# A change to a kernel

A Trainium2 kernel in raw Bass. Each change is traced through the code before it is run; then its result is given, and at the end why.

## The inputs

From the reference program:

~~~python
D_MODEL = 1024
BATCH = 1
SEQ = 512
DEPTH = 1
N_META = 16
GLA_H = 4
GLA_DK = D_MODEL // 2 // GLA_H
GLA_DV = D_MODEL // GLA_H
GLA_LR = 16
GLA_TAU = 16.0
GLA_CHUNK = 64
DSA_H = 16
DSA_DH = D_MODEL // DSA_H
DSA_Q_LORA = D_MODEL // 4
DSA_KV_LAT = D_MODEL // 8
IDX_H = 8
IDX_D = 64
TOPK_MAX = 256
QBLK = 128
ML_H = 4
ML_DK = D_MODEL // 2 // ML_H
ML_DV = D_MODEL // ML_H
ML_CONV = 4
ML_CHUNK = 64
T5_BUCKETS = 32
T5_MAX_DIST = 128
D_FF = 4 * D_MODEL
EPS = 1e-6
NEG = -1e30
COL_SPLITS = (
    GLA_H * GLA_DK, GLA_H * GLA_DK, GLA_H * GLA_DV, GLA_H * GLA_DV, GLA_LR,
    DSA_Q_LORA, DSA_KV_LAT, IDX_D, IDX_H,
    ML_H * ML_DK, ML_H * ML_DK, ML_H * ML_DV, ML_H * ML_DV, ML_H, ML_H,
    D_MODEL, D_MODEL, D_MODEL,
)
N_COLS = sum(COL_SPLITS)
kernel_name = "hybrid_gla_dsa_mlstm_trunk"
~~~

The reference program's inputs, by name, type and shape:

~~~text
x: float32 [1, 512, 1024]
meta_tokens: float32 [16, 1024]
t5_bias: float32 [32, 16]
g_pre_mix: float32 [1, 1024]
w_in: float32 [1, 1024, 9696]
b_in: float32 [1, 9696]
w_gla_a2: float32 [1, 16, 512]
b_gla_a: float32 [1, 512]
g_gla_head: float32 [1, 256]
w_br_gla: float32 [1, 1024, 1024]
g_dsa_q: float32 [1, 256]
w_dsa_uq: float32 [1, 256, 2048]
w_idx_q: float32 [1, 256, 512]
g_dsa_kv: float32 [1, 128]
w_dsa_uv: float32 [1, 16, 128, 64]
idx_ln_g: float32 [1, 64]
idx_ln_b: float32 [1, 64]
w_br_dsa: float32 [1, 1024, 1024]
ml_conv: float32 [1, 4, 1024]
ml_f_bias: float32 [1, 4]
g_ml_head: float32 [1, 256]
w_br_ml: float32 [1, 1024, 1024]
w_out: float32 [1, 1024, 1024]
g_post_mix: float32 [1, 1024]
g_pre_mlp: float32 [1, 1024]
w_up: float32 [1, 1024, 4096]
w_down: float32 [1, 4096, 1024]
g_post_mlp: float32 [1, 1024]
~~~

## The kernel

This version passes the check below. Parts that the changes do not touch are left out, as marked.

~~~python
import concourse.bass as bass
from concourse import mybir
from contextlib import ExitStack
FP32 = mybir.dt.float32
F32R = mybir.dt.float32r
BF16 = mybir.dt.bfloat16
U32 = mybir.dt.uint32
ACT = mybir.ActivationFunctionType
ALU = mybir.AluOpType
D = 1024
SEQ = 512
META = 16
ALL = META + SEQ
HALF = ALL // 2
P = 128
KT = D // P
QT = SEQ // P
# ... lines 18 to 20 left out
DSA_H = 16
IDX_H = 8
# ... lines 23 to 27 left out
LPITCH = 656
# ... lines 29 to 31 left out
TILE_AT = [0, 112, 240, 368, 496]
TILE_ROWS = [112, 128, 128, 128, META]
TILE_KEYS = [128, 256, 384, 512, ALL]
BIAS_AT = [368, 256, 128, 0]
LEVELS = [64, 32, 16, 8, 4, 2, 1]
# ... lines 37 to 60 left out
COLUMNS = {"gq": C_GQ, "gk": C_GK, "gr": C_GR, "cq": C_CQ, "ckv": C_CKV, "ik": C_IK, "mq": C_MQ, "mk": C_MK,
           "mo": C_MO, "gate": C_GATE}
WIDTHS = {"ik": 64, "ig": 64, "ib": 64}
def row_sources(a, name, count, src):
    if name == "small":
        return [((0, 32 * n), a[src][0:1, c0:c0 + 32]) for n, c0 in enumerate(SMALL)]
    if name == "fb":
        return [((0, 64), a[src][0:1, 0:HEADS])]
    w = WIDTHS.get(name, P)
    if src == "ml_conv":
        return [((8 * k, 0), a[src][0, k:k + 1, :].rearrange("k (t p) -> (k t) p", p=P)) for k in range(4)]
    c0 = COLUMNS.get(name, 0)
    part = a[src][0, c0:c0 + count * w].rearrange("(t p) -> t p", p=w)
    if w == 64:
        return [((0, 0), part), ((0, 64), part)]
    return [((0, 0), part)]
# ... lines 77 to 83 stand in the diff
        self.kind, self.m, self.kt, self.both, self.rhs, self.off, self.width = kind, m, kt, both, rhs, off, width
def plan():
    chunks, tiles = [], {}
    state = {"done": 0, "slot": 0, "freed": [0, 0]}
    def tile(name, use, new=0, kind="F", **k):
        t = Tile(kind, **k)
        t.chunks = list(use)
# ... lines 91 to 101 left out
    def chunk(src, c0, ncol, kt=KT, k0=0, twice=False):
        chunks.append(dict(src=src, c0=c0, n=ncol, kt=kt, k0=k0, twice=twice, end=None))
        return len(chunks) - 1
    def feature(name, src, c0, m=P, kt=KT, both=False, twice=False, rhs="x"):
# ... lines 106 to 120 left out
    chunks.append(dict(src="w_in", c0=None, n=P, kt=KT, k0=0, twice=False, end=None))
    tile("small", [len(chunks) - 1], 1, both=True)
# ... lines 123 to 126 left out
    for m in range(4):
        tile(f"iq{m}", [c], int(m == 3), kind="F", m=P, kt=2, both=False, rhs="cq", off=m * P, width=512)
    latents = {}
    def query(h):
        if h // 4 not in latents:
            latents[h // 4] = chunk("w_dsa_uq", h // 4 * 512, 512, 2)
        tile(f"uq{h}", [latents[h // 4]], int(h % 4 == 3), kind="F", m=P, kt=2, both=False, rhs="cq", off=h % 4 * P, width=512)
    def gate(name):
        m = int(name[2:])
        feature(name, "w_in", (C_MO if name[:2] == "mo" else C_GATE + D) + m * P)
# ... lines 137 to 142 stand in the diff
        gate(name)
    for m in range(8):
        feature(f"yb{m}", "w_br_dsa", m * P, rhs="y")
    def gla(h):
        feature(f"gq{h}", "w_in", C_GQ + h * DK)
        feature(f"gk{h}", "w_in", C_GK + h * DK, both=True)
        tile(f"gg{h}", [], 0, kind="G")
    def pairs(name, c0, h):
        for v in range(2):
            feature(f"{name}{2 * h + v}", "w_in", c0 + (2 * h + v) * P)
    def gates(name, c0, m0, m1):
# ... lines 154 to 214 left out
def build(nc, a, line, scratch, rows, out):
    chunks, real, tl = plan()
    ctx = ExitStack()
    with ctx:
        def sb(name, shape, dt=FP32):
            return ctx.enter_context(nc.sbuf_tensor(name, shape, dt))
        def sem(name):
            return ctx.enter_context(nc.semaphore(name))
        def region(offset, specs):
            with ExitStack() as r:
                if offset:
                    r.enter_context(nc.sbuf_tensor(f"below_{specs[0][0]}", [P, offset // 4], FP32))
                return [r.enter_context(nc.sbuf_tensor(n, sh, dt)) for n, sh, dt in specs]
# ... lines 228 to 230 left out
        ident = sb("ident", [P, P])
# ... lines 232 to 240 left out
        small = sb("small", [P, ALL])
# ... lines 242 to 245 left out
        YO = MIXO + KT * SEQ * 4
        LO = YO + DSA_H * SEQ * 4
        PTO = LO + 4 * ALL * 4
        KVO = PTO + (2 * QT + 1) * 2 * P * 4
        xh, xl, mix = region(XO, [("xh", [P, KT, ALL], F32R), ("xl", [P, KT, ALL], F32R), ("mix", [P, KT, SEQ], FP32)])
        rline, oh, t5 = region(MIXO, [("rline", [DSA_H, LPITCH], FP32), ("oh", [BUCKETS, LINE], FP32),
                                      ("t5", [BUCKETS, DSA_H], FP32)])
        (table, L, PT, PTm, kvT, kvn, kvm, keep, low, psm, prec, q4, qlat, S, top8, rl, wi, stage) = region(YO, [
            ("table", [P, DSA_H, SEQ], FP32), ("L", [P, 4, ALL], FP32), ("PT", [P, 2, QT, 2 * P], FP32),
            ("PTm", [META, 2 * P], FP32), ("kvT", [P, ALL], FP32), ("kvn", [P, QT, P], FP32),
            ("kvm", [META, P], FP32), ("keep", [P, QT, ALL], BF16), ("low", [P, 72], FP32), ("psm", [P, 72], FP32),
            ("prec", [P, 72], FP32), ("q4", [P, 2, P], FP32), ("qlat", [P, DSA_H, SEQ], FP32), ("S", [P, QT, ALL], FP32),
            ("top8", [P, 8], FP32), ("rl", [P, 2, ALL], FP32), ("wi", [P, QT, IDX_H], FP32), ("stage", [P, SEQ], FP32)])
        hold = nc.dram_tensor("hold", (KT, P, SEQ), FP32).ap()
# ... lines 260 to 267 stand in the diff
        rk, ckv, ki, sqk = region(SO, [("rk", [P, ALL], FP32), ("ckv", [P, ALL], FP32), ("ki", [P, ALL], FP32),
                                       ("sqk", [P, ALL], FP32)])
        rq, xc = region(SO + QT * ALL * 4 + 64, [("rq", [P, SEQ], FP32), ("xc", [P, ALL], FP32)])
        X, Xm, gbc, junk, brow, ss = region(QO, [
            ("X", [P, QT, D], FP32), ("Xm", [META, D], FP32), ("gbc", [P, D], FP32), ("junk", [P, D], FP32),
            ("brow", [NROW, P], FP32), ("ss", [P, QT + 1], FP32)])
        mixh, mixl = region(XO, [("mixh", [P, KT, SEQ], F32R), ("mixl", [P, KT, SEQ], F32R)])
        yh, yl = region(YO, [("yh", [P, KT, SEQ], F32R), ("yl", [P, KT, SEQ], F32R)])
        AO = YO + 2 * KT * SEQ * 4
        (sgate, gtmp, vb, qh, kh, vh, vm, AT, ATm, sqo, rso, on, km) = region(AO, [
# ... lines 278 to 312 left out
        PA = [ctx.enter_context(nc.psum_tensor(f"PA{i}", [P, 1024], FP32)) for i in range(2)]
# ... lines 314 to 317 left out
        def two(t, n=P):
# ... lines 319 to 324 left out
        raw_in = [sem(f"raw_in{i}") for i in range(NRAW)]
        hi_done, split_done, gemm_done = sem("hi_done"), sem("split_done"), sem("gemm_done")
        gfree = [sem(f"gfree{i}") for i in range(2)]
        act_c, dve_c, pool_c = sem("act_chain"), sem("dve_chain"), sem("pool_chain")
        row_zero, ld_rows, ld_line = sem("row_zero"), sem("ld_rows"), sem("ld_line")
        ld_x, ld_pre = [sem(f"ld_x{t}") for t in range(QT + 1)], sem("ld_pre")
        masks, f16_ok = sem("masks"), sem("first16_ok")
        col_ps, col_ok, ss_zero, rs_ok, xn_ok = sem("col_ps"), sem("col_ok"), sem("ss_zero"), sem("rs_ok"), sem("xn_ok")
        xt_ps, xh_ok, xl_ok = sem("xt_ps"), sem("xh_ok"), sem("xl_ok")
        line_ps, line_ok, table_in = sem("line_ps"), sem("line_ok"), sem("table_in")
        line_out, line_rep = sem("line_out"), sem("line_rep")
        cqsq, kvsq, xcsq, ssq_ps = sem("cqsq"), sem("kvsq"), sem("xcsq"), sem("ssq_ps")
        rq_ok, rk_ok, xc_ok = sem("rq_ok"), sem("rk_ok"), sem("xc_ok")
        cqs_ok, kvT_ok, kn_ok, kvn_ps, kvn_ok = sem("cqs_ok"), sem("kvT_ok"), sem("kn_ok"), sem("kvn_ps"), sem("kvn_ok")
        hold_out, ld_mo, mo_sig = sem("hold_out"), sem("ld_mo"), sem("mo_sig")
        q4_ok, tail_in, gb_sig = sem("q4_ok"), sem("tail_in"), sem("gb_sig")
# ... lines 341 to 347 stand in the diff
        km_ok, sum_sq, av_ps, av_sq, av_ss, av_rs, on_ok = sem("km_ok"), sem("sum_sq"), sem("av_ps"), sem("av_sq"), sem("av_ss"), sem("av_rs"), sem("on_ok")
        sg_ok, silu_ok, y_ok, gate_ok, mix_ok = sem("sg_ok"), sem("silu_ok"), sem("y_ok"), sem("gate_ok"), sem("mix_ok")
        ld_v, zpad, cv_ok, cs_ok, qk_ok = sem("ld_v"), sem("zpad"), sem("cv_ok"), sem("cs_ok"), sem("qk_ok")
        fa_ok, fl_ok, u_ok, M_ok, uT_ps, uT_ok = sem("fa_ok"), sem("fl_ok"), sem("u_ok"), sem("M_ok"), sem("uT_ps"), sem("uT_ok")
        rows_out, mb_ok, md_ok, em_in, em_ok = sem("rows_out"), sem("mb_ok"), sem("md_ok"), sem("em_in"), sem("em_ok")
        s_ps, w_ok, at_ok, dn_ok, dn_sq = sem("s_ps"), sem("w_ok"), sem("at_ok"), sem("dn_ok"), sem("dn_sq")
        ms_ok, ms_d, M_one = sem("ms_ok"), sem("ms_d"), sem("M_one")
        ld_h, ld_g, tok_done, o_ss, h_ok, n_ok = sem("ld_h"), sem("ld_g"), sem("tok_done"), sem("o_ss"), sem("h_ok"), sem("n_ok")
        nt_ps, nh_ok, nl_ok = sem("nt_ps"), sem("nh_ok"), sem("nl_ok")
        U_ok, uh_ok, ul_ok, fin, out_done = sem("U_ok"), sem("uh_ok"), sem("ul_ok"), sem("fin"), sem("out_done")
# ... lines 358 to 364 stand in the diff
            return max(g + 1 - 2 * NHEADS2, 0)
        def pt_a_after(g):
            return g + 1 + (g == TAIL)
        def pairs_of(t, g):
            return t.rearrange("p (s n) -> p s n", s=2)[:, :, 0:TILE_ROWS[g // NHEADS2]]
        @block.sync
        def _(sp):
            for t in range(QT):
                sp.dma_start(X[:, t, :], a["x"][0, t * P:(t + 1) * P, :]).then_inc(ld_x[t], 16)
                if t == 0:
                    sp.dma_start(gbc[:, :], a["g_pre_mix"].broadcast_to([P, D])).then_inc(ld_pre, 16)
            sp.dma_start(Xm[:, :], a["meta_tokens"]).then_inc(ld_x[QT], 16)
            for c in real:
                if c["r"] == NRAW:
                    sp.wait_ge(row_zero, 1)
# ... lines 380 to 387 left out
                if c["r"] >= NRAW:
                    sp.wait_ge(split_done, c["r"] - NRAW + 1)
                if c["r"] == 4:
                    sp.wait_ge(line_ok, 1)
                    sp.dma_start(line, rline[:, 0:LINE]).then_inc(line_out, 16)
                if c["r"] == 6:
                    sp.wait_ge(line_out, 16)
                    sp.dma_start(scratch[:, :, 0:LINE], line.unsqueeze(0).broadcast_to([P, DSA_H, LINE])).then_inc(line_rep, 16)
                if c["r"] == 14:
# ... lines 397 to 402 stand in the diff
                                     a["w_in"][0, :, c0:c0 + 32].rearrange("(k p) n -> p k n", p=P)).then_inc(raw_in[c["raw"]], 16)
                    continue
                src = a[c["src"]][0, c["k0"] * P:(c["k0"] + c["kt"]) * P, c["c0"]:c["c0"] + c["n"]]
                src = src.rearrange("(k p) n -> p k n", p=P)
                w = c["n"] * (2 if c["twice"] else 1)
                dst = wraw[:, c["raw"], 0:c["kt"] * w].rearrange("p (k n) -> p k n", n=w)
                for rep in range(w // c["n"]):
                    sp.dma_start(dst[:, :, rep * c["n"]:(rep + 1) * c["n"]], src).then_inc(raw_in[c["raw"]], 16)
                if c["src"] == "w_down" and c["c0"] == 0 and c["k0"] == 0:
                    sp.wait_ge(h_ok, 2 * QT)
                    sp.dma_start(gains[:, 0, :], a["g_post_mlp"].broadcast_to([P, D])).then_inc(ld_g, 16)
            for t in range(QT):
                for hf in range(2):
                    sp.wait_ge(fin, 2 * t + hf + 1)
                    sp.dma_start(out[0, t * P:(t + 1) * P, hf * SEQ:(hf + 1) * SEQ],
                                 hres[:, t, hf * SEQ:(hf + 1) * SEQ]).then_inc(out_done, 16)
            sp.wait_ge(out_done, 16 * 2 * QT)
        @block.gpsimd
        def _(pool):
            nc.gpsimd.memset(ident[:, :], 0.0).then_inc(pool_c, 1)
# ... lines 423 to 432 left out
            nc.gpsimd.tensor_copy(identb[:, :], ident[:, :]).then_inc(masks, 1)
            nc.gpsimd.tensor_scalar(later_big[:, :], later_neg[:, :], -1.0, 1.0, ALU.mult, ALU.mult).then_inc(masks, 1)
# ... lines 435 to 441 left out
            for l, B in enumerate(LEVELS):
                v = lm[:, l, :].rearrange("p (n b) -> p n b", b=B)
                nc.gpsimd.affine_select(out=v, in_=v, compare_op=ALU.is_ge, fill=0.0, base=B - 1,
                                        pattern=[[2 * B, 64 // B], [0, B]], channel_multiplier=-1).then_inc(masks, 1)
            nc.gpsimd.tensor_copy(sel[:, :].rearrange("p (h q) -> p h q", q=META),
                                  ident[0:META, 0:META].unsqueeze(1).broadcast_to([META, IDX_H, META])).then_inc(masks, 1)
            pool.wait_ge(masks, 3 + len(LEVELS))
# ... lines 449 to 457 stand in the diff
                nc.gpsimd.tensor_scalar(hi, src, 1.0, 1.0, ALU.mult, ALU.mult).then_inc(hi_done, 1)
                pool.wait_ge(hi_done, c["r"] + 1)
                for at in range(0, n, PIECE):
                    to = min(at + PIECE, n)
                    part = nc.gpsimd.tensor_tensor(lo[:, at:to], src[:, at:to], hi[:, at:to].bitcast(FP32), ALU.subtract)
                part.then_inc(split_done, 1)
        @block.scalar
        def _(act):
# ... lines 466 to 472 left out
            def inv_root(t, src, width, wait=False, add=True):
# ... lines 474 to 479 left out
            def whole(name):
                act.wait_ge(gfree[tl[name].slot], tl[name].freed)
# ... lines 482 to 491 left out
            def input_high(t):
                if t == QT:
                    act.wait_ge(xt_ps, KT + 1)
                    nc.scalar.activation(xh[:, :, 0:META], GP[1][:, 0:KT * META].rearrange("p (k m) -> p k m", m=META),
                                         ACT.Copy).then_inc(xh_ok, 1)
                    act.wait_ge(xh_ok, KT + 1)
                    nc.scalar.activation(xm[:, :, 0:META], xh[:, :, 0:META].bitcast(FP32), ACT.Copy).then_inc(xh_ok, 1)
                    return
                for hf in range(2):
                    act.wait_ge(xt_ps, 2 * t + hf + 1)
                    nc.scalar.activation(xh[:, 4 * hf:4 * hf + 4, META + t * P:META + (t + 1) * P],
                                         bank(2 * (t % 2) + hf).rearrange("p (f n) -> p f n", n=P), ACT.Copy).then_inc(xh_ok, 1)
            input_norm(0)
            for t in range(1, QT):
                input_norm(t)
                input_high(t - 1)
                if t == 3:
                    act.wait_ge(line_ps, 1)
                    nc.scalar.activation(rline[:, 0:LINE], GP[0][0:DSA_H, 0:LINE], ACT.Copy, scale=-1.0).then_inc(line_ok, 1)
# ... lines 511 to 515 left out
            def gate_b(m):
                nc.scalar.activation(mix[:, m, :], ready(f"gb{m}")[:, 0:SEQ], ACT.Identity, bias=cc("gate", 8 + m)).then_inc(gfree[tl[f"gb{m}"].slot], 1)
            for k in range(2):
                nc.scalar.activation(cq[:, k, :], ready(f"cq{k}")[:, 0:SEQ], ACT.Identity, bias=cc("cq", k)).then_inc(gfree[tl[f"cq{k}"].slot], 1)
# ... lines 520 to 522 left out
            nc.scalar.activation(two(ki), halves(ready("ik")), ACT.Identity, bias=cc("ik")).then_inc(gfree[tl["ik"].slot], 1)
            act.wait_ge(ssq_ps, 1)
            inv_root(rq[:, :], PA[0][:, 0:SEQ], 2 * P).then_inc(rq_ok, 1)
            nc.scalar.activation(two(small), halves(ready("small")), ACT.Identity, bias=cc("small")).then_inc(gfree[tl["small"].slot], 1)
            act.wait_ge(xc_ok, 1)
            nc.scalar.activation(sqk[:, :], xc[:, :], ACT.Square).then_inc(xcsq, 1)
            nc.scalar.activation(two(ckv), halves(ready("ckv")), ACT.Identity, bias=cc("ckv")).then_inc(gfree[tl["ckv"].slot], 1)
            act.wait_ge(ssq_ps, 3)
            inv_root(two(rk), halves(PA[1]), P).then_inc(rk_ok, 1)
            whole("ckv")
# ... lines 533 to 535 left out
            inv_root(two(rk), halves(PA[1]), P).then_inc(rk_ok, 1)
            act.wait_ge(line_out, 16)
            gate_b(0)
            gate_b(1)
            act.wait_ge(kvn_ps, 1)
            nc.scalar.activation(kvn[:, :, :], PA[0][:, 0:QT * P].rearrange("p (t c) -> p t c", t=QT), ACT.Copy).then_inc(kvn_ok, 1)
# ... lines 542 to 549 stand in the diff
                nc.scalar.activation(stage[:, :], ready(f"mo{m}")[:, 0:SEQ], ACT.Identity, bias=cc("mo", m)).then_inc(gfree[tl[f"mo{m}"].slot], 1)
            def hold_away(m):
                whole(f"mo{m}")
                act.dma_start(hold[m], stage[:, :]).then_inc(hold_out, 16)
            def query(h):
# ... lines 555 to 561 stand in the diff
                    act.wait_ge(sc_acc, v - 1)
# ... lines 563 to 572 stand in the diff
                whole(f"uq{h}")
            nc.scalar.activation(q4[:, :, :].rearrange("p s (h q) -> p (s h) q", q=META), qlat[:, :, TILE_AT[QT]:SEQ],
                                 ACT.Copy).then_inc(q4_ok, 1)
            def exps(v):
                i = v // DSA_H
                r, w = TILE_ROWS[i] if i < QT else P, TILE_KEYS[i]
                act.wait_ge(lg_mn, v + 1)
                nc.scalar.activation(Ls(v)[0:r, 0:w], Ls(v)[0:r, 0:w], ACT.Exp, bias=low[0:r, v:v + 1], scale=-1.0,
# ... lines 581 to 583 left out
            for g in range(GROUPS):
# ... lines 585 to 588 left out
                if i == 0:
                    nc.scalar.activation(pairs_of(PT[:, g % 2, 0, :], g), pairs_of(PA[1][:, 0:2 * P], g), ACT.Copy).then_inc(pt_a, 1)
                else:
                    nc.scalar.activation(PT[:, g % 2, 0:2, :], PA[1][:, 0:4 * P].rearrange("p (j n) -> p j n", j=2),
                                         ACT.Copy).then_inc(pt_a, 1)
                if g == TAIL:
                    nc.scalar.activation(PTm[:, :], GP[1][0:META, SEQ:SEQ + 2 * P], ACT.Copy).then_inc(pt_a, 1)
# ... lines 596 to 598 left out
                if g % 2 and g // 2 < len(GROUP_FILL):
                    name = GROUP_FILL[g // 2]
                    gate_b(int(name[2:])) if name[:2] == "gb" else hold_in(int(name[2:]))
                if g % 2 == 0 and 0 < g // 2 <= len(GROUP_FILL) and GROUP_FILL[g // 2 - 1][:2] == "mo":
                    hold_away(int(GROUP_FILL[g // 2 - 1][2:]))
                act.wait_ge(pv_ps, g + 1)
                if g < TAIL:
                    nc.scalar.activation(qlat[:, h:h + 2, TILE_AT[i]:TILE_AT[i + 1]], pairs_of(GP[g % 2][:, SEQ:SEQ + 2 * P], g),
                                         ACT.Copy).then_inc(ol_ev, 1)
# ... lines 608 to 623 stand in the diff
            for m in range(KT):
                whole(f"gb{m}")
                nc.scalar.activation(mix[:, m, :], mix[:, m, :], ACT.Sigmoid).then_inc(gb_sig, 1)
            lnexp()
            act.wait_ge(yl_b, KT)
            act.dma_start(a2[32:32 + META, :], a["w_gla_a2"][0]).then_inc(ld_a, 16)
            act.dma_start(vb[:, :], a["b_in"][0:1, C_GV:C_GV + D].broadcast_to([P, D])).then_inc(ld_a, 16)
            def gate_of(h):
# ... lines 632 to 635 left out
                nc.scalar.activation(two(gch), halves(ps), ACT.Abs, bias=cc("a2", h)).then_inc(gg_a, 1)
# ... lines 637 to 639 left out
            def level(h, l):
                k = len(LEVELS) * h + l
                act.wait_ge(lv_w, k + 1)
                nc.scalar.activation(E[:, :], E[:, :], ACT.Exp, scale=1.0 / 16.0).then_inc(lv_e, 1)
            def off(h):
# ... lines 645 to 648 left out
                nc.scalar.activation(QQ[:, :], g0[:, META:ALL], ACT.Exp, scale=1.0 / 16.0).then_inc(od_e, 1)
                nc.scalar.activation(gf[:, :], g0[:, META - 1::P], ACT.Exp, scale=1.0 / 16.0).then_inc(od_e, 1)
                seq(nc.scalar.activation(gt[:, :], g0[:, META - 1::P], ACT.Copy, scale=1.0 / 16.0))
                nc.scalar.activation(KHt[:, 0:META], g0[:, 0:META], ACT.Exp, bias=gt[:, 0:1], scale=-1.0 / 16.0).then_inc(od_e, 1)
                for j in range(3):
                    nc.scalar.activation(KHt[:, META + j * P:META + (j + 1) * P], g0[:, META + j * P:META + (j + 1) * P],
                                         ACT.Exp, bias=gt[:, j + 1:j + 2], scale=-1.0 / 16.0).then_inc(od_e, 1)
            def off_out(h):
                if h:
                    act.wait_ge(av_ps, h)
                for q, j in enumerate([2, 1, 0]):
                    act.wait_ge(od_ps, 4 * h + q + 1)
                    w = SEQ - P * (j + 1)
                    nc.scalar.activation(AT[:, j, P:P + w], bank(q)[:, 0:w], ACT.Copy).then_inc(od_ev, 1)
                act.wait_ge(od_ps, 4 * h + 4)
                nc.scalar.activation(ATm[:, :], bank(3)[0:2 * META, :], ACT.Copy).then_inc(od_ev, 1)
# ... lines 665 to 668 left out
            def raw(h, v):
# ... lines 670 to 673 left out
                nc.scalar.activation(gtmp[:, v, :], ps[:, 0:SEQ], ACT.Identity, bias=cc("gr", m)).then_inc(gfree[tl[f"gr{m}"].slot], 1)
# ... lines 675 to 681 left out
            def gate_in(name, at, m):
                ps = ready(f"{name}{m}")
                nc.scalar.activation(gate_store(m), ps[:, 0:SEQ], ACT.Identity, bias=cc("gate", at + m)).then_inc(gfree[tl[f"{name}{m}"].slot], 1)
# ... lines 685 to 689 left out
            def high_parts(base, h):
                for v in range(2):
                    m = 2 * h + v
                    act.wait_ge(y_ok, base + m + 1)
                    nc.scalar.activation(yh[:, m, :], on[:, v, :], ACT.Copy).then_inc(ms_ok, 1)
# ... lines 695 to 775 left out
            def decay(h, j):
# ... lines 777 to 779 left out
                if j < QT - 1:
                    nc.scalar.activation(Wd[:, j % 2, P:SEQ - j * P], Mb[:, (j + 1) * P:SEQ], ACT.Exp, bias=uT[:, j, h:h + 1],
                                         scale=-1.0).then_inc(w_ok, 1)
# ... lines 783 to 882 left out
            def hidden_high(k):
# ... lines 884 to 886 left out
                nc.scalar.activation(uh[:, k % 4, :], U[:, k % FT, :], ACT.Copy).then_inc(uh_ok, 1)
            for m in range(FT):
                ps = ready(f"up{m}")
                nc.scalar.activation(U[:, m, :], ps[:, 0:SEQ], ACT.Relu).then_inc(gfree[tl[f"up{m}"].slot], 1)
# ... lines 891 to 901 left out
        def _(dve):
# ... lines 903 to 911 left out
            def whole(name):
                dve.wait_ge(gfree[tl[name].slot], tl[name].freed)
            def twice(out_, meta, signal):
                nc.vector.tensor_copy(out_.rearrange("p (a b) -> p a b", a=2),
                                      meta.unsqueeze(1).broadcast_to([meta.shape[0], 2, META])).then_inc(signal, 1)
            tt, ts, stt = nc.vector.tensor_tensor, nc.vector.tensor_scalar, nc.vector.scalar_tensor_tensor
# ... lines 918 to 925 left out
            def input_scaled(t):
                dve.wait_ge(rs_ok, t + 1)
                dve.wait_ge(ld_x[t], 16)
                if t == QT:
                    stt(Xm[:, :], Xm[:, :], ss[0:META, QT:QT + 1], gbc[0:META, :], ALU.mult, ALU.mult).then_inc(xn_ok, 1)
                else:
                    stt(X[:, t, :], X[:, t, :], ss[:, t:t + 1], gbc[:, :], ALU.mult, ALU.mult).then_inc(xn_ok, 1)
# ... lines 933 to 953 left out
            nc.vector.tensor_copy(col[:, :], PA[1][:, 0:NROW]).then_inc(col_ok, 1)
            dve.wait_ge(col_ok, 1)
            dve.wait_ge(rq_ok, 1)
            for k in range(2):
                seq(stt(cq[:, k, :], cq[:, k, :], cc("dq", k), rq[:, :], ALU.mult, ALU.mult))
# ... lines 959 to 961 left out
            whole("ik")
            stt(two(xc), halves(PA[0]), -1.0 / P, two(ki), ALU.mult, ALU.add).then_inc(xc_ok, 1)
            dve.wait_ge(rk_ok, 1)
            dve.wait_ge(xc_ok, 1)
            seq(stt(kn[:, :], xc[:, :], cc("ig"), rk[:, :], ALU.mult, ALU.mult))
# ... lines 967 to 973 stand in the diff
                sc = S[0:n_, i - 1, 0:w]
                for r in rounds:
                    if r == 0:
                        seq(tt(S[0:n_, i - 1, own], S[0:n_, i - 1, own], later_neg[0:n_, META:META + n_], ALU.add))
                    if r < TOPK // 8:
                        seq(nc.vector.max(top8[0:n_, :], sc))
                        seq(nc.vector.match_replace(sc, top8[0:n_, :], sc, MARK))
# ... lines 981 to 989 stand in the diff
                if h == 0:
                    ts(S[0:n_, i - 1, 0:w], rl[0:n_, v % 2, 0:w], wi[0:n_, i - 1, h:h + 1], None, ALU.mult).then_inc(sc_acc, 1)
                else:
                    dve.wait_ge(sc_acc, v)
                    stt(S[0:n_, i - 1, 0:w], rl[0:n_, v % 2, 0:w], wi[0:n_, i - 1, h:h + 1], S[0:n_, i - 1, 0:w],
                        ALU.mult, ALU.add).then_inc(sc_acc, 1)
                if v >= IDX_H:
# ... lines 997 to 1007 stand in the diff
                if v >= 6:
                    dve.wait_ge(pt_ps, v // 2 - 2)
                if i < QT:
                    r, w = TILE_ROWS[i], TILE_KEYS[i]
                    lg, bias = bank(v % 2)[0:r, 0:w], table[0:r, h, BIAS_AT[i]:BIAS_AT[i] + w]
                else:
                    dve.wait_ge(tail_in, 16 * DSA_H)
                    r, w = P, ALL
                    lg, bias = PA[0][:, 0:w], table4[:, h, :]
                nc.vector.tensor_tensor_reduce(out=Ls(v)[0:r, 0:w], in0=lg, in1=bias, scale=1.0, scalar=3e38, op0=ALU.add,
                                               op1=ALU.min, accum_out=low[0:r, v:v + 1]).then_inc(lg_mn, 1)
            def normalised(g):
# ... lines 1020 to 1023 left out
                for v in (2 * g, 2 * g + 1):
                    ts(Ls(v)[0:r, 0:w], Ls(v)[0:r, 0:w], prec[0:r, v:v + 1], None, ALU.mult).then_inc(p_nrm, 1)
# ... lines 1026 to 1028 left out
            for g in range(GROUPS):
# ... lines 1030 to 1032 left out
                if i >= 2:
# ... lines 1034 to 1036 left out
                    nc.vector.tensor_copy(PT[:, g % 2, 2:2 + n_, :],
                                          PA[1][:, SEQ:SEQ + n_ * 2 * P].rearrange("p (j n) -> p j n", j=n_)).then_inc(pt_d, 1)
# ... lines 1039 to 1043 left out
            for m in range(KT):
                dve.wait_ge(yh_b, m + 1)
                tt(yl[:, m, :], PA[m % 2][:, 0:SEQ], yh[:, m, :].bitcast(FP32), ALU.subtract).then_inc(yl_b, 1)
            for m in range(KT):
                dve.wait_ge(gb_sig, m + 1)
                tt(mix[:, m, :], mix[:, m, :], ready(f"yb{m}")[:, 0:SEQ], ALU.mult).then_inc(gfree[tl[f"yb{m}"].slot], 1)
# ... lines 1050 to 1054 left out
            def values(name, h, part):
                if part < 2:
                    t = tl[f"{name}{h}{'AB'[part]}"]
                    ps = ready(f"{name}{h}{'AB'[part]}")
                    tt(vh[:, h % 2, 2 * part:2 * part + 2, :], ps[:, 0:2 * DV].rearrange("p (t n) -> p t n", t=2),
                       vb[:, h * DV:(h + 1) * DV].unsqueeze(1).broadcast_to([P, 2, DV]), ALU.add).then_inc(gfree[t.slot], 1)
# ... lines 1061 to 1063 left out
                stt(vm[:, h % 2, :], vb[0:2 * META, h * DV:(h + 1) * DV], first16[:, :], ps[0:2 * META, 0:DV], ALU.mult, ALU.add).then_inc(gfree[tl[f"{name}{h}M"].slot], 1)
            def q_in(h):
                ts(qh[:, h % 2, :], ready(f"gq{h}")[:, 0:SEQ], cc("gq", h), DK ** -0.5, ALU.add, ALU.mult).then_inc(gfree[tl[f"gq{h}"].slot], 1)
            def k_in(h):
                ts(two(kh[:, h % 2, :]), halves(ready(f"gk{h}")), cc("gk", h), None, ALU.add).then_inc(gfree[tl[f"gk{h}"].slot], 1)
            def forget(h):
# ... lines 1070 to 1072 left out
                ts(two(g0), halves(ps), cc("a2", h), 0.0, ALU.add, ALU.min).then_inc(gfree[tl[f"gg{h}"].slot], 1)
# ... lines 1074 to 1376 left out
        def _(pe):
            mm = nc.tensor.matmul
            def rhs(kind, k):
                if kind == "x":
                    return xh[:, k, META:ALL], xl[:, k, META:ALL]
                h_, l_ = {"cq": (cqh, cql), "y": (yh, yl), "n": (nh, nl)}[kind]
                return h_[:, k, :], l_[:, k, :]
            def gemm(name, part=None):
                t = tl[name]
                if part != 1:
                    if t.need:
                        pe.wait_ge(gfree[t.slot], t.need)
                    for c in t.chunks:
                        pe.wait_ge(split_done, chunks[c]["r"] + 1)
                ps = GP[t.slot]
                if t.kind == "F":
                    s0 = chunks[t.chunks[0]]["hl"]
                    for k in (range(t.kt) if part is None else range(part * t.kt // 2, (part + 1) * t.kt // 2)):
                        w = slice(k * t.width + t.off, k * t.width + t.off + t.m)
                        ah, al = rhs(t.rhs, k)
                        for p_, (wt, av, hx) in enumerate([(whi, ah, xh), (whi, al, xl), (wlo, ah, xh)]):
                            st, sp_ = (k == 0 and p_ == 0), (k == t.kt - 1 and p_ == 2)
                            if t.both:
                                for b in range(2):
                                    ins = mm(ps[0:t.m, b * SEQ:b * SEQ + HALF], wt[:, s0, w],
                                             hx[:, k, b * HALF:(b + 1) * HALF], start=st, stop=sp_)
                            else:
                                ins = mm(ps[0:t.m, 0:SEQ], wt[:, s0, w], av, start=st, stop=sp_)
                elif t.kind in ("V", "VM"):
                    s0 = chunks[t.chunks[0]]["hl"]
                    if t.kind == "VM":
                        for k in range(KT):
                            w = slice(k * P, (k + 1) * P)
                            mm(ps[0:2 * META, 0:DV], xm[:, k, :], whi[:, s0:s0 + 2, w], start=(k == 0), stop=False)
                            ins = mm(ps[0:2 * META, 0:DV], xm[:, k, :], wlo[:, s0:s0 + 2, w], start=False, stop=(k == KT - 1))
                    tokens = [] if t.kind == "VM" else [0, 1] if part is None else [part]
                    for i in tokens:
                        tok = slice(META + (t.off + i) * P, META + (t.off + i + 1) * P)
                        o_ = ps[:, i * DV:(i + 1) * DV]
                        for k in range(KT):
                            for p_, (at_, wt) in enumerate([(xh, whi), (xh, wlo), (xl, whi)]):
                                ins = mm(o_, at_[:, k, tok], wt[:, s0:s0 + 2, k * P:(k + 1) * P],
                                         start=(k == 0 and p_ == 0), stop=(k == KT - 1 and p_ == 2))
                else:
                    h = int(name[2:])
                    for b in range(2):
                        ins = mm(ps[:, b * SEQ:b * SEQ + HALF], a2[32:32 + META, h * DK:(h + 1) * DK],
                                 small[32:32 + META, b * HALF:(b + 1) * HALF],
                                 start=True, stop=True)
                if part != 0:
                    ins.then_inc(gemm_done, 1)
# ... lines 1428 to 1444 left out
            pe.wait_ge(masks, 1)
# ... lines 1446 to 1458 left out
            def evacuated(*names):
                for nm in names:
                    pe.wait_ge(gfree[tl[nm].slot], tl[nm].freed)
# ... lines 1462 to 1469 left out
            nc.tensor.transpose(PA[1][:, 0:NROW], brow[:, :], ident[0:NROW, 0:NROW]).then_inc(col_ps, 1)
# ... lines 1471 to 1482 left out
            gemm("ckv")
            pe.wait_ge(xcsq, 1)
            pe.wait_ge(col_ok, 1)
            summed(PA[1], sqk)
            gemm("gb0")
            pe.wait_ge(kvsq, 1)
            pe.wait_ge(rk_ok, 1)
            summed(PA[1], sqk)
            gemm("gb1")
            pe.wait_ge(kvT_ok, 1)
            pe.wait_ge(xc_ok, 1)
# ... lines 1494 to 1527 stand in the diff
                if i:
                    pe.wait_ge(keep_ok, i)
                if v >= 2:
                    pe.wait_ge(lg_mn, v - (i < QT))
                if i < QT:
                    r, w = TILE_ROWS[i], TILE_KEYS[i]
                    drop = keep[:, i - 1, 0:w] if i else later_big[0:r, 0:w]
                    mm(bank(v % 2)[0:r, 0:w], qlat[:, h, TILE_AT[i]:TILE_AT[i + 1]], kvT[:, 0:w], start=True, stop=False)
                    ins = mm(bank(v % 2)[0:r, 0:w], identb[0:r, 0:r], drop, start=False, stop=True)
# ... lines 1537 to 1544 left out
            for g in range(GROUPS):
# ... lines 1546 to 1573 left out
                o_ = GP[g % 2][:, SEQ:SEQ + 2 * P]
                if g < TAIL:
                    for j in range(blocks):
                        ins = mm(pairs_of(o_, g), kvn[:, j, :], pairs_of(PT[:, g % 2, j, :], g), start=(j == 0), stop=(j == i))
                else:
                    for j in range(blocks):
# ... lines 1580 to 1592 stand in the diff
            pe.wait_ge(yl_b, KT)
            gemm("yb0", 1)
            for m in range(1, KT):
                gemm(f"yb{m}")
            pe.wait_ge(ld_a, 32)
            def level(h, l):
                k = 8 * h + l
                if l < len(LEVELS):
# ... lines 1601 to 1622 left out
            def squares(k):
                pe.wait_ge(sum_sq, k + 1)
                mm(bank(2), ones[:, :], sqo[:, 0, :], start=True, stop=True).then_inc(av_ss, 1)
            for nm in ("gq0", "gk0", "gg0", "gv0A", "gv0B", "gv0M"):
                gemm(nm)
            for h in range(HEADS):
# ... lines 1629 to 1662 left out
                mm(bank(3)[0:2 * META, :], km[:, h % 2, :], QQ[:, :], start=True, stop=True).then_inc(od_ps, 1)
# ... lines 1664 to 1795 left out
def kernel(**inputs):
# ... lines 1797 to 1809 left out
    scratch = nc.dram_tensor("line_rows", (P, DSA_H, LPITCH), FP32).ap()
# ... lines 1811 to 1815 left out
~~~

## The check

Each version is built for the chip and then run in the instruction-level simulator with its race detector on. The run must end, and the outputs must be finite and agree with the reference within bounds. A version can fail by a data race, a semaphore race, a deadlock, NaN or inf, wrong values, a read of memory that it has not written, or a refusal by the build. The simulator fills memory that was never written with NaN and refuses most reads of bytes that still belong to an earlier tile.

## Change 1, to the kernel above

~~~diff
--- before.py
+++ after.py
@@ -77,7 +77,8 @@
 NROWDMA = 29
 SMALL = [C_IW, C_GA, C_MI, C_MF]
 SCORE_FILL = {1: ["uq4"], 3: ["uq5"], 5: ["uq6"], 7: ["uq7"], 9: ["uq8", "mo0"], 11: ["uq9"], 13: ["uq10"], 15: ["uq11"],
-              17: ["uq12", "mo1"], 19: ["uq13"], 21: ["uq14"], 23: ["uq15"], 25: ["mo2"], 29: ["mo3"]}
+              17: ["uq12", "mo1"], 19: ["uq13"], 21: ["uq14"], 23: ["uq15", "mo2"]}
+TAIL_FILL = ["mo3"]
 GROUP_FILL = ["gb2", "gb3", "gb4", "gb5", "gb6", "gb7", "mo4", "mo5", "mo6", "mo7"]
 class Tile:
     def __init__(self, kind, m=P, kt=KT, both=False, rhs="x", off=0, width=P):
@@ -137,6 +138,8 @@
     for v in SCORE_FILL:
         for name in SCORE_FILL[v]:
             query(int(name[2:])) if name[:2] == "uq" else gate(name)
+    for name in TAIL_FILL:
+        gate(name)
     for h in range(4):
         query(h)
     for name in GROUP_FILL:
@@ -260,8 +263,10 @@
         (table4,) = region(YO, [("table4", [P, 2, ALL], FP32)])
         QO = KVO + (ALL + QT * P + P) * 4 + QT * ALL * 2 + 3 * 72 * 4 + 2 * P * 4
         SO = QO + DSA_H * SEQ * 4
-        (uvp,) = region(SO, [("uvp", [P, DSA_H, P], FP32)])
-        (kn,) = region(LO, [("kn", [P, ALL], FP32)])
+        (uvw,) = region(SO, [("uvw", [P, DSA_H, 64], FP32)])
+        kn, hsel, qmask, wtail, qtail = region(LO, [
+            ("kn", [P, ALL], FP32), ("hsel", [IDX_H, P], FP32), ("qmask", [P, META], FP32), ("wtail", [P, META], FP32),
+            ("qtail", [P, IDX_H // 2 * META], FP32)])
         cq, sq = region(QO + 4 * SEQ * 4, [("cq", [P, 2, SEQ], FP32), ("sq", [P, 2, SEQ], FP32)])
         cqh, cql = region(PTO, [("cqh", [P, 2, SEQ], F32R), ("cql", [P, 2, SEQ], F32R)])
         (qi,) = region(QO, [("qi", [P, 4, SEQ], FP32)])
@@ -341,7 +346,8 @@
         sc_ps, sc_rl, sc_acc, keep_ok = sem("sc_ps"), sem("sc_rl"), sem("sc_acc"), sem("keep_ok")
         lg_ps, lg_mn, p_exp, p_nrm = sem("lg_ps"), sem("lg_mn"), sem("p_exp"), sem("p_nrm")
         pt_ps, pt_a, pt_d, pv_ps, ol_ev = sem("pt_ps"), sem("pt_a"), sem("pt_d"), sem("pv_ps"), sem("ol_ev")
-        uv_zero, ld_uv, uv_ps, yh_b, yl_b = sem("uv_zero"), sem("ld_uv"), sem("uv_ps"), sem("yh_b"), sem("yl_b")
+        ld_uv, uv_ps, yh_b, yl_b = sem("ld_uv"), sem("uv_ps"), sem("yh_b"), sem("yl_b")
+        tail_sel, qtail_ok, wtail_ok, tw_ps, tw_rl, ts_ps, ts_ok = sem("tail_sel"), sem("qtail_ok"), sem("wtail_ok"), sem("tw_ps"), sem("tw_rl"), sem("ts_ps"), sem("ts_ok")
         ld_a, gla_c, gg_a, gg_l, G_ok = sem("ld_a"), sem("gla_consts"), sem("gg_a"), sem("gg_l"), sem("G_ok")
         lv_w, lv_e, lv_qk, lv_ps, lv_sel = sem("lv_w"), sem("lv_e"), sem("lv_qk"), sem("lv_ps"), sem("lv_sel")
         od_e, od_q, od_ps, od_ev = sem("od_e"), sem("od_q"), sem("od_ps"), sem("od_ev")
@@ -358,7 +364,9 @@
         block = ctx.enter_context(nc.Block())
         NHEADS2 = DSA_H // 2
         ROUNDS = TOPK // 8 + 1
+        SCORES = (QT - 1) * IDX_H
         WIO = 960
+        WTO = 704
         GROUPS = QT * NHEADS2 + 1
         TAIL = GROUPS - 1
         def pt_d_after(g):
@@ -397,6 +405,12 @@
                     sp.wait_ge(line_rep, 16)
                     sp.dma_start(table[:, :, :], bass.AP(tensor=scratch.tensor, offset=P - 1 + META,
                                                          ap=[[DSA_H * LPITCH - 1, P], [LPITCH, DSA_H], [1, SEQ]])).then_inc(table_in, 16)
+                if c is chunks[tl["yb0"].chunks[0]]:
+                    sp.wait_ge(lg_mn, 3 * DSA_H + 3)
+                    for h_ in range(DSA_H):
+                        sp.dma_start(table4[META * (h_ % 8):META * (h_ % 8 + 1), h_ // 8, :],
+                                     bass.AP(tensor=scratch.tensor, offset=h_ * LPITCH + META - 1,
+                                             ap=[[DSA_H * LPITCH - 1, META], [1, ALL]])).then_inc(tail_in, 16)
                 if c["c0"] is None:
                     for n_, c0 in enumerate(SMALL):
                         sp.dma_start(wraw[:, c["raw"], :].rearrange("p (k n) -> p k n", n=P)[:, :, 32 * n_:32 * n_ + 32],
@@ -449,9 +463,6 @@
             for c in real:
                 n = c["kt"] * c["n"] * (2 if c["twice"] else 1)
                 src, hi, lo = wraw[:, c["raw"], 0:n], whi[:, c["hl"], 0:n], wlo[:, c["hl"], 0:n]
-                if c is chunks[tl["yb4"].chunks[0]]:
-                    pool.wait_ge(keep_ok, QT)
-                    nc.gpsimd.memset(uvp[:, :, :], 0.0).then_inc(uv_zero, 1)
                 pool.wait_ge(raw_in[c["raw"]], c["load"])
                 if c["after"]:
                     pool.wait_ge(gemm_done, c["after"])
@@ -542,8 +553,6 @@
             nc.scalar.activation(kvm[:, :], PA[0][0:META, QT * P:(QT + 1) * P], ACT.Copy).then_inc(kvn_ok, 1)
             nc.scalar.activation(wi[:, 0:QT - 1, :], PA[0][:, WIO:WIO + (QT - 1) * IDX_H].rearrange("p (t h) -> p t h", h=IDX_H),
                                  ACT.Copy, scale=IDX_H ** -0.5).then_inc(kvn_ok, 1)
-            nc.scalar.activation(wi[0:META, QT - 1, :], PA[0][0:META, WIO + (QT - 1) * IDX_H:WIO + QT * IDX_H],
-                                 ACT.Copy, scale=IDX_H ** -0.5).then_inc(kvn_ok, 1)
             def hold_in(m):
                 if m:
                     act.wait_ge(hold_out, 16 * m)
@@ -555,7 +564,10 @@
                 nc.scalar.activation(qlat[:, h, :], ready(f"uq{h}")[:, 0:SEQ], ACT.Copy, scale=-float(P) ** -0.5).then_inc(gfree[tl[f"uq{h}"].slot], 1)
             for m in range(4):
                 nc.scalar.activation(qi[:, m, :], ready(f"iq{m}")[:, 0:SEQ], ACT.Copy, scale=0.125).then_inc(gfree[tl[f"iq{m}"].slot], 1)
-            for v in range(QT * IDX_H):
+            for m in range(4):
+                whole(f"iq{m}")
+            nc.scalar.activation(qtail[:, :].rearrange("p (k q) -> p k q", q=META), qi[:, :, TILE_AT[QT]:SEQ], ACT.Copy).then_inc(qtail_ok, 1)
+            for v in range(SCORES):
                 r, w = TILE_ROWS[1 + v // IDX_H], TILE_KEYS[1 + v // IDX_H]
                 act.wait_ge(sc_ps, v + 1)
                 if v >= 2:
@@ -563,10 +575,18 @@
                 nc.scalar.activation(rl[0:r, v % 2, 0:w], PA[v % 2][0:r, 0:w], ACT.Relu).then_inc(sc_rl, 1)
                 for name in SCORE_FILL.get(v, []):
                     query(int(name[2:])) if name[:2] == "uq" else hold_in(int(name[2:]))
-                for name in SCORE_FILL.get(v - 1, []):
+                for name in SCORE_FILL.get(v - 1, []) + (SCORE_FILL.get(v, []) if v == SCORES - 1 else []):
                     if name[:2] == "mo":
                         hold_away(int(name[2:]))
-            act.wait_ge(sc_ps, QT * IDX_H)
+            act.wait_ge(tw_ps, 1)
+            act.wait_ge(sc_acc, SCORES - 1)
+            nc.scalar.activation(rl[:, 0, :], PA[0][:, 0:ALL], ACT.Relu).then_inc(tw_rl, 1)
+            for name in TAIL_FILL:
+                hold_in(int(name[2:]))
+            act.wait_ge(ts_ps, 1)
+            nc.scalar.activation(S[0:META, QT - 1, :], PA[1][0:META, 0:ALL], ACT.Copy).then_inc(ts_ok, 1)
+            for name in TAIL_FILL:
+                hold_away(int(name[2:]))
             for h in range(4):
                 query(h)
             for h in range(DSA_H):
@@ -608,16 +628,9 @@
                 else:
                     nc.scalar.activation(qlat[:, :, TILE_AT[QT]:SEQ], GP[g % 2][:, SEQ:SEQ + 2 * P].rearrange("p (h q) -> p h q", q=META),
                                          ACT.Copy).then_inc(ol_ev, 1)
-                if g == 3 * NHEADS2 + 1:
-                    act.wait_ge(lg_mn, 3 * DSA_H + 3)
-                    for h_ in range(DSA_H):
-                        act.dma_start(table4[META * (h_ % 8):META * (h_ % 8 + 1), h_ // 8, :],
-                                      bass.AP(tensor=scratch.tensor, offset=h_ * LPITCH + META - 1,
-                                              ap=[[DSA_H * LPITCH - 1, META], [1, ALL]])).then_inc(tail_in, 16)
                 if g == TAIL - 2:
-                    act.wait_ge(uv_zero, 1)
-                    act.dma_start(uvp[:, 0::2, 0:64], a["w_dsa_uv"][0, 0::2].rearrange("h c d -> c h d")).then_inc(ld_uv, 16)
-                    act.dma_start(uvp[:, 1::2, 64:P], a["w_dsa_uv"][0, 1::2].rearrange("h c d -> c h d")).then_inc(ld_uv, 16)
+                    act.wait_ge(keep_ok, QT)
+                    act.dma_start(uvw[:, :, :], a["w_dsa_uv"][0].rearrange("h c d -> c h d")).then_inc(ld_uv, 16)
             for m in range(KT):
                 act.wait_ge(uv_ps, m + 1)
                 nc.scalar.activation(yh[:, m, :], PA[m % 2][:, 0:SEQ], ACT.Copy).then_inc(yh_b, 1)
@@ -967,7 +980,14 @@
             ts(kn[:, :], kn[:, :], cc("ib"), None, ALU.add).then_inc(kn_ok, 1)
             dve.wait_ge(rk_ok, 2)
             stt(kvT[:, :], ckv[:, :], cc("dkv"), rk[:, :], ALU.mult, ALU.mult).then_inc(kvT_ok, 1)
-            dve.wait_ge(kvn_ok, 4)
+            dve.wait_ge(masks, 3 + len(LEVELS))
+            nc.vector.tensor_copy(hsel[:, :].rearrange("h (two k q) -> h two k q", two=2, q=META),
+                                  ident[0:IDX_H, 0:IDX_H].rearrange("h (k two) -> h two k", two=2).unsqueeze(3).broadcast_to([IDX_H, 2, IDX_H // 2, META])).then_inc(tail_sel, 1)
+            nc.vector.tensor_reduce(out=qmask[:, :], in_=ident[:, :].rearrange("p (m q) -> p q m", q=META),
+                                    axis=mybir.AxisListType.X, op=ALU.add).then_inc(tail_sel, 1)
+            dve.wait_ge(kvn_ok, 3)
+            dve.wait_ge(tail_sel, 2)
+            stt(wtail[:, :], PA[0][:, WTO:WTO + META], IDX_H ** -0.5, qmask[:, :], ALU.mult, ALU.mult).then_inc(wtail_ok, 1)
             def topk(i, rounds):
                 n_, w = TILE_ROWS[i], TILE_KEYS[i]
                 own = slice(w - n_, w)
@@ -981,9 +1001,9 @@
                     if r == TOPK // 8:
                         seq(ts(keep[0:n_, i - 1, 0:w], sc, MARK / 2, BIG, ALU.is_gt, ALU.mult))
                         tt(keep[0:n_, i - 1, own], keep[0:n_, i - 1, own], later_big[0:n_, META:META + n_], ALU.max).then_inc(keep_ok, 1)
-            dve.wait_ge(masks, 2)
-            beside = [(1, r) for r in range(ROUNDS)] + [(2, r) for r in range((QT - 1) * IDX_H - ROUNDS)]
-            for v in range(QT * IDX_H):
+            order = [(t, r) for t in range(1, QT + 1) for r in range(ROUNDS)]
+            beside, rest = order[:SCORES - IDX_H], order[SCORES - IDX_H:]
+            for v in range(SCORES):
                 i, h = 1 + v // IDX_H, v % IDX_H
                 n_, w = TILE_ROWS[i], TILE_KEYS[i]
                 dve.wait_ge(sc_rl, v + 1)
@@ -997,11 +1017,11 @@
                     tile_, r = beside[v - IDX_H]
                     dve.wait_ge(sc_acc, tile_ * IDX_H)
                     topk(tile_, [r])
-            dve.wait_ge(sc_acc, QT * IDX_H)
+            dve.wait_ge(sc_acc, SCORES)
+            dve.wait_ge(ts_ok, 1)
             dve.wait_ge(table_in, 16)
-            rest = [(2, r) for r in range((QT - 1) * IDX_H - ROUNDS, ROUNDS)] + [(t, r) for t in (3, 4) for r in range(ROUNDS)]
             def ranked_after(g):
-                return 2 * g if g < 16 else 32 + g - 16
+                return 3 * g if g < 8 else 24 + 2 * (g - 8) if g < 16 else 40 + g - 16
             def logits(v):
                 i, h = v // DSA_H, v % DSA_H
                 dve.wait_ge(lg_ps, v + 1)
@@ -1494,34 +1514,49 @@
             evacuated("small")
             for t in range(QT):
                 nc.tensor.transpose(PA[0][:, t * P:(t + 1) * P], kvT[:, t * P:(t + 1) * P], ident[:, :])
-                n_ = TILE_ROWS[t + 1]
-                nc.tensor.transpose(PA[0][0:n_, WIO + t * IDX_H:WIO + (t + 1) * IDX_H],
-                                    small[0:IDX_H, (t + 1) * P:(t + 1) * P + n_], ident[0:IDX_H, 0:IDX_H])
+                if t < QT - 1:
+                    nc.tensor.transpose(PA[0][:, WIO + t * IDX_H:WIO + (t + 1) * IDX_H],
+                                        small[0:IDX_H, (t + 1) * P:(t + 2) * P], ident[0:IDX_H, 0:IDX_H])
+            pe.wait_ge(tail_sel, 1)
+            mm(PA[0][:, WTO:WTO + META], hsel[:, :], small[0:IDX_H, SEQ:ALL], start=True, stop=True)
             nc.tensor.transpose(PA[0][0:META, QT * P:(QT + 1) * P], kvT[:, QT * P:ALL], ident[:, :]).then_inc(kvn_ps, 1)
             pe.wait_ge(cqs_ok, 1)
             for m in range(4):
                 gemm(f"iq{m}")
             pe.wait_ge(kn_ok, 1)
-            pe.wait_ge(kvn_ok, 4)
+            pe.wait_ge(kvn_ok, 3)
+            pe.wait_ge(wtail_ok, 1)
             pe.wait_ge(rk_ok, 2)
             for m in range(4):
                 evacuated(f"iq{m}")
-            for v in range(QT * IDX_H):
+            for v in range(SCORES):
                 i, h = 1 + v // IDX_H, v % IDX_H
                 n_, w = TILE_ROWS[i], TILE_KEYS[i]
                 if v >= 2:
                     pe.wait_ge(sc_rl, v - 1)
                 r = slice(64 * (h % 2), 64 * (h % 2) + 64)
-                for c0 in range(0, w, SEQ):
-                    ins = mm(PA[v % 2][0:n_, c0:min(c0 + SEQ, w)], qi[r, h // 2, TILE_AT[i]:TILE_AT[i] + n_],
-                             kn[r, c0:min(c0 + SEQ, w)], start=True, stop=True)
-                ins.then_inc(sc_ps, 1)
+                mm(PA[v % 2][0:n_, 0:w], qi[r, h // 2, TILE_AT[i]:TILE_AT[i] + n_],
+                   kn[r, 0:w], start=True, stop=True).then_inc(sc_ps, 1)
                 for name in SCORE_FILL.get(v, []):
                     gemm(name)
+            pe.wait_ge(sc_rl, SCORES - 1)
+            pe.wait_ge(qtail_ok, 1)
+            for c in (slice(0, SEQ), slice(SEQ, ALL)):
+                for s_ in range(2):
+                    r = slice(64 * s_, 64 * s_ + 64)
+                    ins = mm(PA[0][r, c], qtail[r, :], kn[r, c], start=True, stop=True)
+            ins.then_inc(tw_ps, 1)
+            for name in TAIL_FILL:
+                gemm(name)
+            pe.wait_ge(tw_rl, 1)
+            pe.wait_ge(sc_rl, SCORES)
+            for c in (slice(0, SEQ), slice(SEQ, ALL)):
+                ins = mm(PA[1][0:META, c], wtail[:, :], rl[:, 0, c], start=True, stop=True)
+            ins.then_inc(ts_ps, 1)
             for h in range(4):
                 gemm(f"uq{h}")
             evacuated(*[f"uq{h}" for h in range(DSA_H)])
-            pe.wait_ge(sc_rl, QT * IDX_H)
+            pe.wait_ge(ts_ok, 1)
             pe.wait_ge(masks, 3 + len(LEVELS))
             def logits(v):
                 i, h = v // DSA_H, v % DSA_H
@@ -1580,13 +1615,13 @@
                         mm(o_, kvn[:, j, :], PT[:, g % 2, j, :], start=(j == 0), stop=False)
                     ins = mm(o_, kvm[:, :], PTm[:, :], start=False, stop=True)
                 ins.then_inc(pv_ps, 1)
-            pe.wait_ge(ld_uv, 32)
+            pe.wait_ge(ld_uv, 16)
             pe.wait_ge(ol_ev, GROUPS)
             for m in range(KT):
                 if m >= 2:
                     pe.wait_ge(yl_b, m - 1)
                 for s_ in range(2):
-                    ins = mm(PA[m % 2][:, 0:SEQ], uvp[:, 2 * m + s_, :], qlat[:, 2 * m + s_, :], start=(s_ == 0), stop=(s_ == 1))
+                    ins = mm(PA[m % 2][64 * s_:64 * s_ + 64, 0:SEQ], uvw[:, 2 * m + s_, :], qlat[:, 2 * m + s_, :], start=True, stop=True)
                 ins.then_inc(uv_ps, 1)
             pe.wait_ge(yl_b, KT - 2)
             gemm("yb0", 0)
~~~

### Trace

**Step 1. Hunks in order.**
- Lists: `SCORE_FILL` ends at 23 and `mo3` moves to `TAIL_FILL`. `plan()` places it between `mo2` and `uq0`.
- SBUF: `uvw` [128,16,64] replaces `uvp` at SO. `hsel`, `qmask`, `wtail`, `qtail` follow `kn` at LO.
- Semaphores: `uv_zero` goes and seven new ones appear. `SCORES`=24, `WTO`=704.
- SP: the `table4` loads move here from ACT, at `yb0`'s chunk.
- Pool: the memset and its `keep_ok` wait go.
- ACT: the fourth `kvn_ok` increment goes, `qtail` is written, the loop has 24 trips, then tail ReLU, tail copy into `S`, `mo3`; `uvw` takes one DMA.
- DVE: `hsel`, `qmask`, `wtail`; a new top-k schedule.
- PE: `hsel` matmul, tail matmuls in PA[0] and PA[1], `uvw` matmuls on two column halves.

**Step 2. SBUF at LO.** `L` has 2112-byte rows from LO. `kn` fills row 0; `hsel` is 2112–2624, `qmask` to 2688, `wtail` to 2752, `qtail` to 3008, all inside `L` row 1. Could the first logits overwrite a live operand? `L` is written by DVE after `lg_ps`. PE issues logits after every matmul that reads `kn`, `hsel`, `qtail` or `wtail`, and the Trainium skill (TensorE) states that matmuls complete in program order. DVE's own read of `qmask` precedes `wtail_ok`, which PE waits on. The `cqh` region starts at PTO, LO+8448, clear of them.

**Step 3. SBUF at SO.** `uvw` takes 4096 bytes, over `S` rows 0 and 1. `act.wait_ge(keep_ok, QT)` precedes the DMA, and the fourth `keep_ok` follows all rankings of all tiles. ACT's new write of `S[0:META, 3]` lands on `sqk` (SO+6336 to 8448); PE's last reads of `sqk` end in `ssq_ps`, which ACT awaited before the last `inv_root`. Closed.

**Step 4. Constants.** Is `hsel` right? `ident[0:8,0:8]` as `h two k`, broadcast over q, gives `hsel[h, 64*two+16*k+q]`=1 where h=2k+two. Out and in are both [8,2,4,16]. `qmask[p,q]` sums `ident[p,16m+q]` over m, so it is 1 where p%16=q. `ident` is complete, since DVE waits `masks` 10: two early increments, seven levels, one `sel`. Pool raises them all before its chunk loop. This wait also covers the removed `masks` 2.

**Step 5. `wtail`.** `mm(PA[0][:, WTO:WTO + META], hsel, small[0:IDX_H, SEQ:ALL])` has K=8, M=128, N=16, in columns 704–719, clear of 512–639 and 960–983. It yields w[head(p), q]. `start=True` clears bits in that bank, but nothing there accumulates. PE waits `tail_sel` 1, and DVE raises it before its own `kvn_ok` wait, so there is no cycle. DVE reads PA[0] after `kvn_ok` 3, when all three ACT reads are done, so no two engines share the bank. `dve.wait_ge(tail_sel, 2)` orders `qmask`. PE waits `wtail_ok` before PA[0] is rewritten. ACT now makes exactly three `kvn_ok` increments, and both printed waits say 3; waits in left-out lines cannot be checked.

**Step 6. Score loop.** v=0: PA[0], `w`=256. v=8: tile 2, `w`=384. v=23: tile 3, head 7, PA[1], `w`=512, one bank, so dropping the column split is sound. At v=23 ACT evacuates `uq15` and `mo2`, then the appended list runs `hold_away(2)`. Would `hold_in(3)` hang on `hold_out` 48? `mo0` left at v=10, `mo1` at 18, `mo2` at 23, so 48 arrives.

**Step 7. Tail products.** `pe.wait_ge(sc_rl, SCORES - 1)` is 23, so v=22's read of PA[0] is over. Matmul s_: `qtail[64s:64s+64,:]` against `kn` on the same rows, out to PA[0] rows 64s+16k+q, which is head 2k+s; this matches `hsel`. `qtail` comes from `qi` columns 496–511 after all four `whole`.

Do s_=0 and s_=1 clash? They are different row tiles with no wait between them, writing one bank. The Trainium skill (PSUM) quotes the vendor that different row tiles may not access one bank at once, while its measured error is for one bank × quadrant. Here the quadrants are 0–1 and 2–3, disjoint, and different column tiles. Bits are cleared per quadrant, so neither `start` disturbs the other. The measured collision does not cover this; the vendor wording leaves a risk.

**Step 8. Tail ReLU and sum.** ACT waits `tw_ps` and `sc_acc` 23, which ends DVE's read of `rl[:,0]` at v=22. All 128 rows of PA[0] columns 0–527 are written. PE runs `mo3` (its slot was freed by `uq15`), then waits `tw_rl` and `sc_rl` 24, and writes PA[1] rows 0–15. Sum over p of `wtail[p,q]` times ReLU is the weighted head sum, with the 8^-0.5 scale in `wtail`. ACT copies to `S` and raises `ts_ok`. ACT's `hold_in(3)` needs only `mo3`, issued before PE's `tw_rl` wait. No cycle. `query(0..3)` overwrites `qi` after `ts_ps`, past all PE reads.

**Step 9. Logits start.** PE waits `ts_ok`, and `tw_rl` earlier, so PA[0] and PA[1] are both free. DVE waits `ts_ok` before `rest`, so row 3 of `S` is written before tile 4 is ranked.

**Step 10. Top-k schedule.** `TOPK` is in left-out lines; the old split needs `ROUNDS`≤24, and the old end count of 44 at g=28 fits 17. Then `beside` is 16 rounds of tile 1, and `rest` is 1+51=52. Tile 1 ends at count 1, tile 2 at 18 (g=6), tile 3 at 35 (g=14), tile 4 at 52 (g=28, as before). Logits of tiles 1 to 4 belong to groups 8, 16, 24 and 32, with a few groups of lead, so each `keep_ok` comes in time. The loop that consumes `ranked_after` is left out.

**Step 11. `table4` on SP.** SP blocks at `yb0`'s chunk until `lg_mn` 51, v=50 done: heads 0–2 of tile 3 read. 4224 bytes cover heads 0, 1 and part of 2. Can logits 50 need a later chunk? `GROUP_FILL` all precede `yb0` in `plan()`, and `yb0`'s gemm follows the groups. `scratch` is ordered by SP's `line_rep` wait. DVE waits all 256 of `tail_in`. No hang.

**Step 12. `uvw`.** One DMA gives 16, and PE waits 16. Each matmul has K=128, M=64, output at partition 0 or 64, both `start=True` in separate quadrants. Every row is written, so the zero padding is not missed. ACT's `keep_ok` wait at g=30 follows DVE's finish at 28.

**Step 13. Weighing.** No certain fault was found. The riskiest new access is the pair of row tiles into one PA[0] bank in step 7; `r = slice(64 * s_, 64 * s_ + 64)` on the output keeps the quadrants apart. The next risk is the unseen consumer of `ranked_after`. The forecast is that the version should pass.

Verdict before the run: it passes the check (chance of passing: 77 in 100).

### Result

The version passed the check.

## Why change 1 passed

A near version failed with a data race:

~~~text
PsumBankConflict: PSUM bank conflict (core 0): DVE READ(PA0) and the earlier Activation READ(PA0) both use PSUM bank 5, partitions 0-31, and nothing orders them: the earlier instruction is Activation instruction #47 and engine DVE is only synchronized with Activation instructions through #42.
Prior Instruction I-2048 : ACT Activation out=[dt.float32@wi_set:[[32, 128], [1, 24]]] in=[dt.float32@PA0_set+960:[[1024, 128], [1, 24]], 0, 0.3535533905932738, 0] func=ActivationFunctionType.Copy  update:S[kvn_ok]++1
[cut]
~~~

From that version to this one:

~~~diff
--- before.py
+++ after.py
@@ -986,8 +986,7 @@
             nc.vector.tensor_reduce(out=qmask[:, :], in_=ident[:, :].rearrange("p (m q) -> p q m", q=META),
                                     axis=mybir.AxisListType.X, op=ALU.add).then_inc(tail_sel, 1)
-            dve.wait_ge(kvn_ps, 1)
+            dve.wait_ge(kvn_ok, 3)
             dve.wait_ge(tail_sel, 2)
             stt(wtail[:, :], PA[0][:, WTO:WTO + META], IDX_H ** -0.5, qmask[:, :], ALU.mult, ALU.mult).then_inc(wtail_ok, 1)
-            dve.wait_ge(kvn_ok, 3)
             def topk(i, rounds):
                 n_, w = TILE_ROWS[i], TILE_KEYS[i]
~~~

The easiest place to break was the DVE read that forms `wtail`. It reads `PA[0][:, WTO:WTO + META]`, columns 704–719. ACT reads columns 512–639 (`kvm`) and 960–983 (`wi`) of the same tensor. A bank holds 512 fp32 columns, so all three lie in the second bank of `PA[0]`, which the message calls bank 5. The columns are disjoint, but the rule is not about columns: the Trainium skill's PSUM page says two engines on one bank × quadrant collide, ScalarE read against VectorE read included. The checker enforces this as `PsumBankConflict`.

The near version waited only `dve.wait_ge(kvn_ps, 1)` before `stt`. That orders DVE behind PE, whose matmuls complete in order, but not behind ACT's copies. The message names the pair: the `wi` copy at `PA0_set+960`, scale 0.3535533905932738 = `IDX_H ** -0.5`, and the DVE read, with DVE synchronized only through Activation #42 and the copy at #47. That version had `dve.wait_ge(kvn_ok, 3)` after the `stt`, too late.

Here it stands before the `stt`. ACT makes three `kvn_ok` increments, for `kvn`, `kvm` and `wi`, so at 3 every ACT read of that bank is over. PE waits `wtail_ok` before it writes `PA[0]` again.

The trace in hindsight. The forecast was right. Step 5 decided it: "DVE reads PA[0] after `kvn_ok` 3, when all three ACT reads are done, so no two engines share the bank" is the closure whose absence failed the near version.

Step 8 is false in "ACT's `hold_in(3)` needs only `mo3`": `hold_in` also has `act.wait_ge(hold_out, 16 * m)`, here 48, which step 6 had shown to arrive.

Step 3 (the last `ssq_ps` wait), step 8 (the slot "freed by `uq15`") and step 10 (`TOPK`, the loop using `ranked_after`) rested on left-out lines. The pass settles for the simulator step 13's doubt about that consumer and step 7's row-tile pair; it does not settle the row-tile pair on the chip.

To carry over. When a change adds a PSUM read on one engine to a bank that another engine is also evacuating, check that the wait before it covers that engine's reads too, even at disjoint columns, and not just the matmul that produced the data.
